# A change to a kernel

A Trainium2 kernel in raw Bass. Each change is traced through the code before it is run; then its result is given, and at the end why.

## The inputs

From the reference program:

~~~python
D_MODEL = 1024
BATCH = 1
SEQ = 512
DEPTH = 1
CHUNK = 64
SSD_DIM = D_MODEL
SSD_HEAD_DIM = 64
SSD_HEADS = SSD_DIM // SSD_HEAD_DIM
SSD_NGROUPS = 2
SSD_STATE = 128
SSD_CONV = 4
POOL_DIM = D_MODEL
POOL_WINDOWS = (2, 4, 8, 16)
POOL_GROUPS = len(POOL_WINDOWS)
POOL_GROUP_DIM = POOL_DIM // POOL_GROUPS
MIX_DIM = SSD_DIM + POOL_DIM
CONV_DIM = SSD_DIM + 2 * SSD_NGROUPS * SSD_STATE
IN_DIM = SSD_DIM + CONV_DIM + SSD_HEADS + POOL_DIM
D_FF = 2816
NORM_EPS = 1e-6
kernel_name = "hybrid_ssd_pool_macaron_block"
_drawn_inputs = setup_inputs
def setup_inputs(seed: int = 0) -> dict:
    key = jax.random.key(seed)
    ks = jax.random.split(key, 24)
    f32 = jnp.float32
    def nrm(k, shape, scale):
        return jax.random.normal(k, shape, f32) * scale
    def gain(k, shape):
        return 1.0 + 0.05 * jax.random.normal(k, shape, f32)
    L = DEPTH
    dt0 = jnp.exp(jax.random.uniform(ks[9], (L, SSD_HEADS), f32) * (math.log(0.1) - math.log(1e-3)) + math.log(1e-3))
    dt_bias = dt0 + jnp.log(-jnp.expm1(-dt0))
    return {
        "x": jax.random.normal(ks[0], (BATCH, SEQ, D_MODEL), f32),
        "ffn1_norm": gain(ks[1], (L, D_MODEL)),
        "ffn1_w_gate": nrm(ks[2], (L, D_MODEL, D_FF), D_MODEL ** -0.5),
        "ffn1_w_up": nrm(ks[3], (L, D_MODEL, D_FF), D_MODEL ** -0.5),
        "ffn1_w_down": nrm(ks[4], (L, D_FF, D_MODEL), D_FF ** -0.5),
        "mix_norm": gain(ks[5], (L, D_MODEL)),
        "w_in": nrm(ks[6], (L, D_MODEL, IN_DIM), D_MODEL ** -0.5),
        "conv_w": nrm(ks[7], (L, SSD_CONV, CONV_DIM), SSD_CONV ** -0.5),
        "conv_b": nrm(ks[8], (L, CONV_DIM), 0.02),
        "dt_bias": dt_bias,
        "a_log": jnp.log(jax.random.uniform(ks[10], (L, SSD_HEADS), f32, 1.0, 16.0)),
        "d_skip": gain(ks[11], (L, SSD_HEADS)),
        "ssd_norm": gain(ks[12], (L, SSD_DIM)),
        "pool_w": nrm(ks[13], (L, POOL_GROUPS, POOL_GROUP_DIM, POOL_GROUP_DIM), POOL_GROUP_DIM ** -0.5),
        "pool_scale": gain(ks[14], (L, POOL_DIM)),
        "w_out": nrm(ks[15], (L, MIX_DIM, D_MODEL), MIX_DIM ** -0.5),
        "ffn2_norm": gain(ks[16], (L, D_MODEL)),
        "ffn2_w_gate": nrm(ks[17], (L, D_MODEL, D_FF), D_MODEL ** -0.5),
        "ffn2_w_up": nrm(ks[18], (L, D_MODEL, D_FF), D_MODEL ** -0.5),
        "ffn2_w_down": nrm(ks[19], (L, D_FF, D_MODEL), D_FF ** -0.5),
        "final_norm": gain(ks[20], (D_MODEL,)),
    }
def setup_inputs(seed=0):
    import zlib
    import numpy as np
    out = dict(_drawn_inputs(seed))
    spreads = {}
    factors = {'conv_b': 4.047, 'ffn2_norm': 3.817}
    for name, (base, spread) in spreads.items():
        noise = np.random.default_rng([zlib.crc32(name.encode()), seed]).standard_normal(out[name].shape)
        drawn = base * np.exp(spread * noise) if base else spread * noise
        out[name] = __import__('jax').numpy.asarray(drawn.astype(out[name].dtype))
    for name, factor in factors.items():
        out[name] = (out[name] * factor).astype(out[name].dtype)
    return out
~~~

## The kernel

This version passes the check below. Parts that the changes do not touch are left out, as marked.

~~~python
from contextlib import ExitStack
import numpy as np
import concourse.bass as bass
from concourse import mybir
F32 = mybir.dt.float32
F32R = mybir.dt.float32r
ALU = mybir.AluOpType
ACT = mybir.ActivationFunctionType
P = 128
S = 512
D = 1024
DK = D // P
# ... lines 13 to 16 left out
HD = D // HEADS
GROUPS = 2
HG = HEADS // GROUPS
LOW = 32
SPLIT = LOW + HEADS
STATE = 128
CH = 128
NC = S // CH
HALF = S // 2
TAPS = 4
CONV = D + 2 * GROUPS * STATE
CT = CONV // P
# ... lines 29 to 31 left out
RING = 4
UB = 8
DOWN = (6, 6, 5, 5)
DOWN0 = (0, 6, 12, 17)
LAST_BANK, LAST_TOKENS, LAST_STAT = (5, 1), (7, 3), (0, 2)
N_GU = 2 * FT
N_DOWN = 4 * DK
M_FFN1 = 0
# ... lines 40 to 50 left out
R_N1, R_MIX, R_N2, R_CW, R_CB = 0, 8, 16, 24, 24 + TAPS * CT
R_SSDN = R_CB + CT
R_PS = R_SSDN + DK
R_ALL = R_PS + DK
POOL_BANKS = (1, 0, 2, 3, 4, 5, 6, 7)
SCRATCH = ("dt", "b0", "b1", "acs", "col", "x0", "x1", "x2", "x3", "state00", "state01", "state02",
           "x4", "x5", "x6", "x7", "state10", "state11", "state12", "stat0", "stat1")
SC = {name: i for i, name in enumerate(SCRATCH)}
U_ORDER = (6, 7, 4, 5, 2, 3, 0, 1)
SPLIT_AT = (12, 14, 15)
def cols(tile):
    return slice(tile * S, (tile + 1) * S) if isinstance(tile, int) else bass.ds(tile * S, S)
def block(tile):
    return slice(tile * P, (tile + 1) * P) if isinstance(tile, int) else bass.ds(tile * P, P)
def one(i):
    return slice(i, i + 1) if isinstance(i, int) else bass.ds(i, 1)
def build(nc, t, out):
    with ExitStack() as ctx:
        def sb(name, shape, dt=F32):
            return ctx.enter_context(nc.sbuf_tensor(name, shape, dt))
        def sem(name):
            return ctx.enter_context(nc.semaphore(name))
        raw = sb("w_raw", [P, RING, UB, P])
        whi = sb("w_hi_part", [P, RING, UB, P], F32R)
        wlo = sb("w_lo_part", [P, RING, UB, P], F32R)
        xT = sb("xT", [P, DK * S])
        xghi = sb("xghi", [P, DK * S], F32R)
        xglo = sb("xglo", [P, DK * S], F32R)
        rstd = sb("rstd", [P, S])
        sq = sb("sq", [P, 2, S])
        sumsq = sb("sumsq", [P, S])
        ones = sb("ones", [P, P])
        ident = sb("ident", [P, P])
        causal = sb("causal", [P, P])
        par = sb("par", [P, R_ALL])
        eps = sb("eps", [P, 1])
# ... lines 87 to 91 left out
        tok_rms = sb("tok_rms", [P, 2, NC])
        base = (nc.sbuf_base + 63) // 64 * 64
        def at(name, offset, shape, dt=F32):
            return nc.alloc_sbuf_tensor_at(name, shape, dt, offset=base + offset)
        KB = 1024
        acthi = at("acthi", 0, [P, FT * S], F32R)
# ... lines 98 to 103 stand in the diff
        gain_out = gate_buf[:, 0, :]
        act32 = at("act32", 96 * KB, [P, 2, S])
        xnew = act32
        xtok = at("xtok", 100 * KB, [P, NC, D])
        xdt = at("xdt", 0, [P, DK, NC, P])
        prev = at("prev", 16 * KB, [P, GROUPS, NC - 1, HG * HD])
        gm = at("gm", 28 * KB, [P, GROUPS, S])
        mixhi = at("mixhi", 0, [P, DK * S], F32R)
        mixlo = at("mixlo", 16 * KB, [P, DK * S], F32R)
        sp0 = [[at(f"sp0{n}{k}", (4 * i + 2 * k) * KB, [P, S], F32R) for k in range(2)] for i, n in enumerate("hl")]
        sp1 = [[at("sp1h0", 16 * KB, [P, S], F32R), at("sp1h1", 18 * KB, [P, S], F32R)],
               [at("sp1l0", 20 * KB, [P, S], F32R), at("sp1l1", 28 * KB, [P, S], F32R)]]
        xsT = at("xsT", 32 * KB, [P, DK * S])
# ... lines 117 to 142 left out
        PB = [ctx.enter_context(nc.psum_tensor(f"bank{i}", [P, S], F32)) for i in range(8)]
        landed = [sem(f"landed{i}") for i in range(RING)]
        w_hi, w_lo = sem("w_hi"), sem("w_lo")
        unit_done = sem("unit_done")
        x_landed = [sem(f"x_landed{i}") for i in range(DK // 2)]
        norm_landed, par_landed, alog_landed, gain_landed = sem("norm_landed"), sem("par_landed"), sem("alog_landed"), sem("gain_landed")
        out_landed = sem("out_landed")
        consts, pool_own = sem("consts"), sem("pool_own")
        x_in, x_ready = sem("x_in"), sem("x_ready")
        par_T, par_ready = sem("par_T"), sem("par_ready")
        xg_hi, xg_lo = sem("xg_hi"), sem("xg_lo")
        sq_ready, sum_own = sem("sq_ready"), sem("sum_own")
        stat_ready, std_ready, rstd_ready = sem("stat_ready"), sem("std_ready"), sem("rstd_ready")
# ... lines 156 to 158 left out
        pads, sel_made, sel_ready = sem("pads"), sem("sel_made"), sem("sel_ready")
        conv_id, tap_ready, conv_done, conv_sum, silu_done = (
            sem("conv_id"), sem("tap_ready"), sem("conv_done"), sem("conv_sum"), sem("silu_done"))
        scr_ready, scr_read = sem("scr_ready"), sem("scr_read")
        dt_fm_ready, abs_ready, exp_ready, aexp_ready = (
            sem("dt_fm_ready"), sem("abs_ready"), sem("exp_ready"), sem("aexp_ready"))
        a_ready, acs_hi, acs_lo = sem("a_ready"), sem("acs_hi"), sem("acs_lo")
        decay_in, decay_ready = sem("decay_in"), sem("decay_ready")
        g_mm, gm_ready = sem("g_mm"), sem("gm_ready")
        xst_ready, prev_ready = sem("xst_ready"), sem("prev_ready")
        a_bc, d_ready, e_ready, ea_ready = sem("a_bc"), sem("d_ready"), sem("e_ready"), sem("ea_ready")
        m_ready, ce_ready, y_done, y_read = sem("m_ready"), sem("ce_ready"), sem("y_done"), sem("y_read")
        win_ready, pooled_ready = sem("win_ready"), sem("pooled_ready")
        sp_hi, sp_lo, pool_mm, pool_hi, pool_lo = (
            sem("sp_hi"), sem("sp_lo"), sem("pool_mm"), sem("pool_hi"), sem("pool_lo"))
        sz_ready, yg_ready, ysq_ready, ysum_own = sem("sz_ready"), sem("yg_ready"), sem("ysq_ready"), sem("ysum_own")
        grms_ready, grstd_ready, yn_ready = sem("grms_ready"), sem("grstd_ready"), sem("yn_ready")
        mix_hi, mix_lo = sem("mix_hi"), sem("mix_lo")
        tok_ready, tok_read = sem("tok_ready"), sem("tok_read")
# ... lines 178 to 183 stand in the diff
        wu = [w[0].rearrange("(k p) f -> p k f", p=P) for w in (t["ffn1_w_up"], t["ffn2_w_up"])]
        wd = [w[0].rearrange("(k p) f -> p k f", p=P) for w in (t["ffn1_w_down"], t["ffn2_w_down"])]
        w_in = t["w_in"][0].rearrange("(k p) f -> p k f", p=P)
        w_out = t["w_out"][0].rearrange("(k p) f -> p k f", p=P)
        pool_w = t["pool_w"][0].rearrange("g (k p) f -> p (g k) f", p=P)
# ... lines 189 to 194 stand in the diff
            return slice(h * HALF, (h + 1) * HALF)
        def doublings(i):
            return U_ORDER[i] // 2 + 1
        def pool_output(engine, q):
            if q % 4 == 3:
                engine.wait_ge(unit_done, M_MIX + U_POOL + q // 4 + 1)
            else:
                engine.wait_ge(pool_mm, q + 1 - (q + 1) // 4)
        blk = ctx.enter_context(nc.Block())
# ... lines 204 to 214 stand in the diff
                sp.dma_start(dst, src).then_inc(landed[slot(m)], 16)
            def ffn_fetch(f, m0):
                def gate_up(i):
                    for j in range(4):
                        w = (wg, wu)[j % 2][f]
# ... lines 220 to 226 stand in the diff
                    for j in range(4):
# ... lines 228 to 239 stand in the diff
            sp.dma_start(skip_row[:, :], t["d_skip"][0].partition_broadcast(P)).then_inc(alog_landed, 16)
            m = M_MIX
            fetch(m + U_DT, 0, w_in[:, :, T0:T0 + P])
            for i, tile in enumerate(CONV_ORDER):
                fetch(m + U_CONV + i, 0, w_in[:, :, C0 + tile * P:C0 + (tile + 1) * P])
# ... lines 245 to 250 left out
            for i in range(DK):
                fetch(m + U_OUTP + i, 0, w_out[:, DK:2 * DK, block(i)])
            for i in range(DK):
                fetch(m + U_OUTS + i, 0, w_out[:, 0:DK, block(i)])
            ffn_fetch(1, M_FFN2)
            for c in range(NC):
                sp.wait_ge((out_even, out_odd)[c % 2], c // 2 + 1)
                sp.dma_start(out[0, block(c), :], xtok[:, c, :]).then_inc(out_landed, 16)
            sp.wait_ge(out_landed, 16 * NC)
        @blk.gpsimd
        def _(pool):
            pool.memset(ident[:, :], 0.0).then_inc(pool_own, 1)
# ... lines 263 to 268 stand in the diff
            pool.affine_select(out=causal[:, :], in_=causal[:, :], compare_op=ALU.is_ge, fill=0.0,
                               base=0, pattern=[[1, P]], channel_multiplier=-1).then_inc(consts, 1)
# ... lines 271 to 282 stand in the diff
                        add(i * 2 + e, e)
                if adds % 2:
                    add(adds - 1, 0)
            def gates(f):
                with pool.Fori(0, FT // 2) as i:
                    for e in range(2):
# ... lines 289 to 295 stand in the diff
            pool.memset(proj[:, :, :], 0.0).then_inc(pads, 1)
            pool.memset(conv[:, :, :], 0.0).then_inc(pads, 1)
            pool.memset(sel32[:, :, :], 0.0).then_inc(pool_own, 1)
            pool.wait_ge(pool_own, 3)
# ... lines 300 to 305 left out
            def state_input(j):
# ... lines 307 to 311 left out
                pool.tensor_tensor(
                    xst[:, j % 4, :, :].rearrange("p c (e q) -> p c e q", e=2),
                    xdt[:, j, 0:NC - 1, :].rearrange("p c (e q) -> p c e q", e=2), w, ALU.mult).then_inc(xst_ready, 1)
# ... lines 315 to 351 left out
            for j in range(DK):
                pool.wait_ge(grstd_ready, j // 4 + 1)
                pool.tensor_tensor(xsT[:, cols(j)], xsT[:, cols(j)], cbuf[:, j // 4, :], ALU.mult).then_inc(yn_ready, 1)
            sum_squares(2)
            gates(1)
            sum_squares(3, DK - 1)
        @blk.scalar
        def _(act):
            def convert(m, i=0):
                act.wait_ge(landed[slot(m)], use(m, i))
                if not (isinstance(i, int) and m + RING * i < RING):
                    act.wait_ge(unit_done, i * RING + (m - RING + 1))
                act.activation(whi[:, slot(m)], raw[:, slot(m)], ACT.Copy).then_inc(w_hi, 1)
            def norm_hi(p, d, gain):
                act.wait_ge(x_ready, d + (DK * p + 1))
# ... lines 367 to 377 stand in the diff
                act.activation(sq[:, 0, :], PB[6][:, :], ACT.Sqrt, bias=eps[:, 0:1], scale=1.0 / D).then_inc(std_ready, 1)
            def gate_up(f, m0, i, split=0):
                for j in range(4):
                    e, hidden = j // 2, i * 2 + (FT * f + j // 2)
                    if j % 2 == 0:
                        act.wait_ge(g_scaled, hidden + 1)
                        act.activation(gsilu[:, e, :], gscaled[:, e, :], ACT.Silu).then_inc(g_silu, 1)
                    else:
                        act.wait_ge(act_ready, hidden + 1)
                        act.activation(acthi[:, cols(i * 2 + e)], act32[:, e, :], ACT.Copy).then_inc(act_hi, 1)
                    if j >= split:
                        convert(m0 + j + RING, i)
            for i in range(DK // 2):
                two = slice(2 * i * P, 2 * (i + 1) * P)
                act.dma_start(xload[:, :, two],
                              t["x"][0, :, two].rearrange("(c p) f -> p c f", p=P)).then_inc(x_landed[i], 16)
            act.wait_ge(par_T, 1)
# ... lines 395 to 416 stand in the diff
            with act.Fori(0, DK // 2) as i:
                for e in range(2):
                    for j in range(4):
                        if j == 3:
                            square(1, i * 2 + e, e, xT[:, cols(i * 2 + e)])
                            norm_hi(1, i * 2 + e, R_MIX)
                        convert(N_GU + 4 * e + j + RING, i * 2)
            M = M_MIX
            rms(1)
            convert(M + U_DT + RING)
            def silu(i):
                tile = CONV_ORDER[i]
                dst = (xsT[:, cols(tile)] if tile < DK else
# ... lines 430 to 436 left out
            for i, tile in enumerate(CONV_ORDER):
# ... lines 438 to 442 left out
                act.activation(conv[:, i % 2, PAD:], proj[:, i % 2, PAD:], ACT.Identity,
                               bias=par[:, R_CB + tile:R_CB + tile + 1],
                               scale=par[:, R_CW + 3 * CT + tile:R_CW + 3 * CT + tile + 1]).then_inc(conv_id, 1)
                act.activation(ebuf[:, i % 2, :], proj[:, i % 2, PAD - 3:PAD + S - 3], ACT.Copy,
                               scale=par[:, R_CW + tile:R_CW + tile + 1]).then_inc(tap_ready, 1)
# ... lines 448 to 482 left out
            for g in range(4):
                for d in range(2):
                    q, tile = 2 * g + d, U_ORDER[2 * g + d]
                    pool_output(act, q)
                    act.activation(xghi[:, cols(tile)], PB[POOL_BANKS[q]][:, :], ACT.Copy,
                                   scale=par[:, R_PS + tile:R_PS + tile + 1]).then_inc(pool_hi, 1)
# ... lines 489 to 503 left out
            for g in range(GROUPS):
                n = SC[f"stat{g}"]
                act.wait_ge(scr_ready, n + 1)
                act.activation(cbuf[:, g, :], PB[2 + n % 2][:, :], ACT.Sqrt,
                               bias=eps[:, 0:1], scale=1.0 / (HG * HD)).then_inc(grms_ready, 1)
            for i in range(4):
                for j in (2 * i, 2 * i + 1):
                    act.wait_ge(yn_ready, j + 1)
                    act.activation(mixhi[:, cols(j)], xsT[:, cols(j)], ACT.Copy,
                                   scale=par[:, R_SSDN + j:R_SSDN + j + 1]).then_inc(mix_hi, 1)
                convert(M + U_OUTP + 4 + i + RING)
            with act.Fori(0, 2) as i:
                for j in range(4):
                    square(2, i * 4 + j, j % 2, xT[:, cols(i * 4 + j)])
                    norm_hi(2, i * 4 + j, R_N2)
                    convert(M + U_OUTS + j + RING, i)
            rms(2)
            gate_up(1, M_FFN2, 0)
            with act.Fori(1, FT // 2) as i:
                gate_up(1, M_FFN2, i)
            act.wait_ge(g_silu, 2 * FT)
            act.dma_start(gain_out, t["final_norm"].partition_broadcast(P)).then_inc(gain_landed, 16)
            def down(i, last=False):
                for e in range(1 if last else 2):
                    for j in range(4):
                        convert(M_FFN2 + N_GU + 4 * e + j + RING, i * 2)
                        if j == 3:
                            square(3, i * 2 + e, e, xnew[:, e, :])
# ... lines 532 to 538 stand in the diff
                two = slice(2 * h, 2 * h + 2)
                act.wait_ge(tstat, h + 1)
                act.activation(tok_rms[:, 0, two], PB[LAST_STAT[h]][:, 0:2], ACT.Sqrt,
                               bias=eps[:, 0:1], scale=1.0 / D).then_inc(tstd, 1)
                act.wait_ge(trstd, h + 1)
                act.wait_ge(tok_read, DK + h)
                c = 2 * h + 1
                act.activation(xtok[:, c, :], xtok[:, c, :], ACT.Copy, scale=tok_rms[:, 1, c:c + 1]).then_inc(out_odd, 1)
        @blk.vector
        def _(dve):
# ... lines 549 to 553 left out
            def convert(m, i=0):
                dve.wait_ge(w_hi, i * RING + (m + 1))
                dve.tensor_tensor(wlo[:, slot(m)], raw[:, slot(m)], whi[:, slot(m)].bitcast(F32),
                                  ALU.subtract).then_inc(w_lo, 1)
            def norm_lo(p, d, gain):
                dve.wait_ge(xg_hi, d + (DK * p + 1))
                dve.scalar_tensor_tensor(out=xglo[:, cols(d)], in0=xT[:, cols(d)], scalar=par[:, one(d + gain)],
                                         in1=xghi[:, cols(d)].bitcast(F32), op0=ALU.mult,
                                         op1=ALU.subtract).then_inc(xg_lo, 1)
            def inverse(p):
                dve.wait_ge(std_ready, p + 1)
                dve.reciprocal(rstd[:, :], sq[:, 0, :]).then_inc(rstd_ready, 1)
                dve.wait_ge(rstd_ready, p + 1)
            def gate_up(f, m0, i, split=0):
                for j in range(4):
                    e, hidden = j // 2, i * 2 + (FT * f + j // 2)
                    dve.wait_ge(unit_done, i * RING + (m0 + j + 1))
                    if j % 2 == 0:
                        dve.tensor_tensor(gscaled[:, e, :], PB[j][:, :], rstd[:, :], ALU.mult).then_inc(g_scaled, 1)
                    else:
                        dve.wait_ge(g_r, hidden + 1)
                        dve.tensor_tensor(act32[:, e, :], PB[j][:, :], gsilu[:, e, :], ALU.mult).then_inc(act_ready, 1)
                        dve.wait_ge(act_hi, hidden + 1)
                        dve.tensor_tensor(actlo[:, cols(i * 2 + e)], act32[:, e, :],
# ... lines 578 to 599 stand in the diff
            with dve.Fori(0, DK // 2) as i:
                for e in range(2):
                    for j in range(4):
                        d = i * 2 + e
                        if j == 3:
                            dve.wait_ge(unit_done, i * 8 + (N_GU + 4 * e + 4))
                            dve.scalar_tensor_tensor(out=xT[:, cols(d)], in0=PB[4 + e][:, :], scalar=0.5,
                                                     in1=xT[:, cols(d)], op0=ALU.mult, op1=ALU.add).then_inc(x_ready, 1)
                            norm_lo(1, d, R_MIX)
                        convert(N_GU + 4 * e + j + RING, i * 2)
# ... lines 610 to 613 left out
            def project(q, dst):
                dve.wait_ge(unit_done, M + q + 1)
                rows = dst.shape[0]
                dve.tensor_tensor(dst, PB[q % 2][0:rows, :], rstd[0:rows, :], ALU.mult).then_inc(proj_read, 1)
# ... lines 618 to 644 left out
            def state(g, c):
                n = SC[f"state{g}{c}"]
                bank = scratch(n)
# ... lines 648 to 699 left out
            for e in range(2):
                rows = slice(e * HD, (e + 1) * HD)
# ... lines 702 to 704 left out
            for i, tile in enumerate(CONV_ORDER):
# ... lines 706 to 738 left out
                if m == 7:
                    dve.wait_ge(acs_hi, 1)
                    low = slice(LOW, SPLIT)
                    dve.tensor_tensor(acs_split[low, :], acsT[low, :], acs_split[low, :].bitcast(F32),
                                      ALU.subtract).then_inc(acs_lo, 1)
                if m == 7:
                    bank = scratch(SC["col"])
# ... lines 746 to 825 left out
            with dve.Fori(0, 2) as i:
                for j in range(4):
                    d = i * 4 + j
                    dve.wait_ge(unit_done, d + (M + U_OUTS + 1))
                    dve.tensor_tensor(xT[:, cols(d)], PB[4 + j % 2][:, :], xT[:, cols(d)], ALU.add).then_inc(x_ready, 1)
# ... lines 831 to 834 left out
            with dve.Fori(1, FT // 2) as i:
                gate_up(1, M_FFN2, i)
            def tokens(d, e):
                dve.wait_ge(tok_ready, d + 1)
                dve.tensor_tensor(xtok[:, :, block(d)], PB[6 + e][:, :].rearrange("p (c f) -> p c f", c=NC),
                                  gain_out[:, block(d)].unsqueeze(1).to_broadcast([P, NC, P]), ALU.mult).then_inc(tok_read, 1)
            def down(i, last=False):
                for e in range(1 if last else 2):
                    d = i * 2 + e
                    for j in range(4):
                        m = N_GU + 4 * e + j
                        if j == 1 and not (isinstance(i, int) and i == 0 and e == 0):
                            tokens(d - 1, 1 - e)
# ... lines 848 to 854 stand in the diff
            dve.wait_ge(gain_landed, 16)
            down(0)
            with dve.Fori(1, DK // 2 - 1) as i:
                down(i)
# ... lines 859 to 865 stand in the diff
                                         in1=xT[:, d * S + h * HALF:d * S + (h + 1) * HALF],
                                         op0=ALU.mult, op1=ALU.add).then_inc(half_ready, 1)
                two = slice(2 * h, 2 * h + 2)
                dve.wait_ge(half_tok, h + 1)
                dve.tensor_tensor(xtok[:, two, block(d)],
                                  PB[LAST_TOKENS[h]][:, 0:HALF].rearrange("p (c f) -> p c f", c=2),
                                  gain_out[:, block(d)].unsqueeze(1).to_broadcast([P, 2, P]), ALU.mult).then_inc(tok_read, 1)
                dve.wait_ge(tstd, h + 1)
                dve.reciprocal(tok_rms[:, 1, two], tok_rms[:, 0, two]).then_inc(trstd, 1)
# ... lines 875 to 877 left out
                dve.tensor_scalar(xtok[:, c, :], xtok[:, c, :], tok_rms[:, 1, c:c + 1], None, ALU.mult).then_inc(out_even, 1)
        @blk.tensor
        def _(pe):
            def products(bank, m, i, blocks, hi, lo, k0, first=True, last=True, ready=None,
                         order=None, midway=None, width=P):
                pe.wait_ge(w_hi, i * RING + (m + 1))
                pe.wait_ge(w_lo, i * RING + (m + 1))
                s = slot(m)
                for n, k in enumerate(order or range(blocks)):
# ... lines 887 to 890 left out
                    h, l = hi[:, cols(k0 + k)], lo[:, cols(k0 + k)]
                    w, wl = whi[:, s, k, 0:width], wlo[:, s, k, 0:width]
                    pe.matmul(bank, w, h, start=first and n == 0, stop=False)
                    pe.matmul(bank, w, l, start=False, stop=False)
# ... lines 895 to 912 stand in the diff
                    d = i * 2 + e
                    for j in range(4):
                        if j == 0:
                            if isinstance(i, int) and i == 0:
                                pe.wait_ge(x_ready, DK * (2 * f + 1))
                            else:
                                pe.wait_ge(x_ready, d + (DK * (2 * f + 1) - 1))
                        pe.wait_ge(act_lo, FT * f + DOWN0[j] + DOWN[j])
                        products(PB[4 + e][:, :], m0 + N_GU + 4 * e + j, i * 2, DOWN[j], acthi, actlo, DOWN0[j],
                                 first=j == 0, last=j == 3)
                        if j == 0 and behind and not (isinstance(i, int) and i == 0 and e == 0):
                            behind(d - 1, 1 - e)
            pe.wait_ge(consts, 4)
            pe.wait_ge(norm_landed, 16)
# ... lines 927 to 976 stand in the diff
            with pe.Fori(1, DK // 2) as i:
                down(0, M_FFN1, i)
            M = M_MIX
            def scratch(n):
# ... lines 981 to 983 left out
            def project(m, ready=None, midway=None):
                if m >= 2:
                    pe.wait_ge(proj_read, m - 1)
                products(PB[m % 2][:, :], M + m, 0, UB, xghi, xglo, 0, ready=ready, midway=midway)
            def chunks_to_tokens(bank, src, width=P, off=0, rows=P):
                for c in range(NC):
                    mm = pe.transpose(bank[:, off + c * width:off + (c + 1) * width], src[:, block(c)],
# ... lines 991 to 1005 left out
            def scan(tile):
# ... lines 1007 to 1011 left out
                for c in range(NC):
                    for e in range(2):
                        rows = slice(e * HD, (e + 1) * HD)
                        mm = pe.matmul(PB[6 + tile % 2][rows, block(c)], xdt[:, tile, c, rows], ebuf[:, e, block(c)],
                                       start=True, stop=c == 0)
                    for e in range(2 if c else 0):
                        rows = slice(e * HD, (e + 1) * HD)
                        q = (2 * tile + e) % HG * HD
                        mm = pe.matmul(PB[6 + tile % 2][rows, block(c)], prev[:, g, c - 1, q:q + HD],
# ... lines 1021 to 1027 left out
            for i in range(CT):
# ... lines 1029 to 1040 left out
                if m == 5:
                    pe.wait_ge(a_ready, 1)
                    bank = scratch(SC["acs"])
                    for c in range(NC):
                        mm = pe.matmul(bank[0:SPLIT, block(c)], a2[:, c, :], causal[:, :], start=True, stop=True)
                    mm.then_inc(scr_ready, 1)
                if m == 7:
                    pe.wait_ge(scr_read, SC["acs"] + 1)
                    bank = scratch(SC["col"])
# ... lines 1050 to 1053 left out
                if m == 10:
                    for g in range(GROUPS):
                        for c in range(NC):
                            mm = pe.matmul(PB[4 + g][:, block(c)], bT[:, g, block(c)], cT[:, g, block(c)],
# ... lines 1058 to 1074 left out
            for g in range(4):
# ... lines 1076 to 1080 left out
                hi, lo = splits[g]
                for d in range(2):
# ... lines 1083 to 1086 left out
                    bank = PB[POOL_BANKS[q]][:, :]
                    for k in range(2):
# ... lines 1089 to 1091 left out
                        mm = pe.matmul(bank, wlo[:, slot(m), b, :], hi[k][:, :], start=False, stop=k == 1)
# ... lines 1093 to 1112 left out
            def to_tokens(d, e):
                pe.wait_ge(x_ready, d + (3 * DK + 1))
                if not (isinstance(d, int) and d < 2):
                    pe.wait_ge(tok_read, d - 1)
                for c in range(NC):
                    mm = pe.transpose(PB[6 + e][:, block(c)], xnew[:, e, block(c)], ident[:, :])
                mm.then_inc(tok_ready, 1)
            down(1, M_FFN2, 0, to_tokens)
            with pe.Fori(1, DK // 2 - 1) as i:
                down(1, M_FFN2, i, to_tokens)
            down(1, M_FFN2, DK // 2 - 1, to_tokens, tiles=1)
            def finish(h):
                pe.wait_ge(half_ready, h + 1)
# ... lines 1126 to 1132 stand in the diff
                    pe.matmul(total, sumsq[:, block(2 * h + c)], ones[:, 0:1], start=True, stop=False)
                    mm = pe.matmul(total, sq[:, 1, block(2 * h + c)], ones[:, 0:1], start=False, stop=True)
                mm.then_inc(tstat, 1)
            pe.wait_ge(x_ready, 4 * DK - 2)
            pe.wait_ge(tok_read, DK - 2)
            for h in range(2):
                for j in range(4):
                    m = M_FFN2 + N_GU + 4 * (DK - 1) + j
                    pe.wait_ge(w_hi, m + 1)
                    pe.wait_ge(w_lo, m + 1)
                    for k in range(DOWN[j]):
                        t0 = (DOWN0[j] + k) * S + h * HALF
                        hi, lo = acthi[:, t0:t0 + HALF], actlo[:, t0:t0 + HALF]
                        bank = PB[LAST_BANK[h]][:, 0:HALF]
                        first, last = j == 0 and k == 0, j == 3 and k == DOWN[3] - 1
                        pe.matmul(bank, whi[:, slot(m), k, :], hi, start=first, stop=False)
                        pe.matmul(bank, whi[:, slot(m), k, :], lo, start=False, stop=False)
                        mm = pe.matmul(bank, wlo[:, slot(m), k, :], hi, start=False, stop=last)
# ... lines 1151 to 1172 left out
~~~

## The check

Each version is built for the chip and then run in the instruction-level simulator with its race detector on. The run must end, and the outputs must be finite and agree with the reference within bounds. A version can fail by a data race, a semaphore race, a deadlock, NaN or inf, wrong values, a read of memory that it has not written, or a refusal by the build. The simulator fills memory that was never written with NaN and refuses most reads of bytes that still belong to an earlier tile.

## Change 1, to the kernel above

~~~diff
--- before.py
+++ after.py
@@ -98,6 +98,9 @@
         actlo = at("actlo", 44 * KB, [P, FT * S], F32R)
         xload = at("xload", 0, [P, NC, D])
         prow = at("prow", 16 * KB, [P, P])
+        in_diag = at("in_diag", 64 * KB, [P, S])
+        in_sq_out = at("in_sq_out", 68 * KB, [P, NC, D])
+        in_rms = tok_rms
         gate_buf = at("gate_buf", 88 * KB, [P, 2, D])
         gscaled = gate_buf[:, 0, :].rearrange("p (e s) -> p e s", e=2)
         gsilu = gate_buf[:, 1, :].rearrange("p (e s) -> p e s", e=2)
@@ -178,6 +181,9 @@
         half_done, half_ready, half_sq, half_tok = (
             sem("half_done"), sem("half_ready"), sem("half_sq"), sem("half_tok"))
         tstat, tstd, trstd = sem("tstat"), sem("tstd"), sem("trstd")
+        half_landed = [sem(f"half_landed{i}") for i in range(RING)]
+        first_hi, first_lo = sem("first_hi"), sem("first_lo")
+        in_sq, in_inv, in_diags = sem("in_sq"), sem("in_inv"), sem("in_diags")
         out_even, out_odd = sem("out_even"), sem("out_odd")
         dve_own = sem("dve_own")
         wg = [w[0].rearrange("(k p) f -> p k f", p=P) for w in (t["ffn1_w_gate"], t["ffn2_w_gate"])]
@@ -189,6 +195,8 @@
         Z0, C0, T0, V0 = 0, D, D + CONV, D + CONV + HEADS
         def slot(m):
             return m % RING
+        def sums_before(p):
+            return (DK + 1) * (p - 1) + 1
         def use(m, i):
             return (m // RING) * 16 + 16 + i * 16
         def half(h):
@@ -204,11 +212,8 @@
         @blk.sync
         def _(sp):
             def fetch(m, i, src, blocks=UB, width=P):
-                if isinstance(i, int) and m + RING * i == 1:
-                    sp.wait_ge(x_landed[-2], 16)
-                if not (isinstance(i, int) and m + RING * i < RING):
-                    sp.wait_ge(w_hi, i * RING + (m - RING + 1))
-                    sp.wait_ge(w_lo, i * RING + (m - RING + 1))
+                sp.wait_ge(w_hi, i * RING + (m - RING + 1))
+                sp.wait_ge(w_lo, i * RING + (m - RING + 1))
                 dst = raw[:, slot(m), 0:blocks, :]
                 if width != P:
                     dst = raw[:, slot(m), :, :].rearrange("p (g c) n -> p g (c n)", c=width // P)
@@ -220,7 +225,8 @@
                         c = i * (2 * P) + (j // 2) * P
                         c = slice(c, c + P) if isinstance(c, int) else bass.ds(c, P)
                         fetch(m0 + j, i, w[:, :, c])
-                gate_up(0)
+                if f:
+                    gate_up(0)
                 with sp.Fori(1, FT // 2) as i:
                     gate_up(i)
                 with sp.Fori(0, DK) as i:
@@ -228,12 +234,20 @@
                         fetch(m0 + N_GU + j, i, wd[f][:, DOWN0[j]:DOWN0[j] + DOWN[j], block(i)], DOWN[j])
             rows = ((t["ffn1_norm"], R_N1), (t["mix_norm"], R_MIX), (t["ffn2_norm"], R_N2),
                     (t["ssd_norm"], R_SSDN), (t["pool_scale"], R_PS), (t["conv_b"], R_CB))
-            for a, r in rows:
+            def row(a, r, landing):
                 v = a[0].rearrange("(k p) -> k p", p=P)
-                sp.dma_start(prow[r:r + v.shape[0], :], v).then_inc(par_landed if r else norm_landed, 16)
+                sp.dma_start(prow[r:r + v.shape[0], :], v).then_inc(landing, 16)
+            row(*rows[0], norm_landed)
+            for lo in (0, UB // 2):
+                ks = slice(lo, lo + UB // 2)
+                for m in range(RING):
+                    w = (wg, wu)[m % 2][0]
+                    landing = half_landed[m] if lo == 0 else landed[m]
+                    sp.dma_start(raw[:, m, ks, :], w[:, ks, block(m // 2)]).then_inc(landing, 16)
+            for a, r in rows[1:]:
+                row(a, r, par_landed)
             sp.dma_start(prow[R_CW:R_CW + TAPS * CT, :],
                          t["conv_w"][0].rearrange("w (k p) -> (w k) p", p=P)).then_inc(par_landed, 16)
-            sp.wait_ge(x_landed[0], 16)
             ffn_fetch(0, M_FFN1)
             sp.dma_start(dt_bias[:, :], t["dt_bias"][0].rearrange("(h a) -> h a", a=1)).then_inc(alog_landed, 16)
             sp.dma_start(a_exp[:, :], t["a_log"][0].partition_broadcast(P)).then_inc(alog_landed, 16)
@@ -263,6 +277,7 @@
             pool.memset(causal[:, :], 1.0).then_inc(pool_own, 1)
             pool.memset(ones[:, :], 1.0).then_inc(consts, 1)
             pool.memset(eps[:, :], EPS).then_inc(consts, 1)
+            pool.memset(sumsq[:, :], 0.0).then_inc(sum_own, 1)
             pool.wait_ge(pool_own, 2)
             pool.affine_select(out=ident[:, :], in_=ident[:, :], compare_op=ALU.not_equal, fill=1.0,
                                base=0, pattern=[[-1, P]], channel_multiplier=1).then_inc(consts, 1)
@@ -271,12 +286,11 @@
             for i in range(PAD):
                 pool.memset(inv_count[:, i:i + 1], 1.0 / (i + 1)).then_inc(consts, 1)
             def sum_squares(p, adds=DK):
-                if p:
-                    pool.wait_ge(rstd_ready, p)
+                pool.wait_ge(rstd_ready, p)
                 pool.memset(sumsq[:, :], 0.0).then_inc(sum_own, 1)
                 def add(d, e):
-                    pool.wait_ge(sq_ready, d + (DK * p + 1))
-                    pool.wait_ge(sum_own, d + ((DK + 1) * p + 1))
+                    pool.wait_ge(sq_ready, d + (DK * (p - 1) + 1))
+                    pool.wait_ge(sum_own, d + (sums_before(p) + 1))
                     pool.tensor_tensor(sumsq[:, :], sumsq[:, :], sq[:, e, :], ALU.add).then_inc(sum_own, 1)
                 with pool.Fori(0, adds // 2) as i:
                     for e in range(2):
@@ -289,7 +303,6 @@
                         pool.wait_ge(g_silu, i * 2 + (FT * f + e + 1))
                         pool.wait_ge(rstd_ready, 1 + 2 * f)
                         pool.tensor_tensor(gsilu[:, e, :], gsilu[:, e, :], rstd[:, :], ALU.mult).then_inc(g_r, 1)
-            sum_squares(0)
             gates(0)
             sum_squares(1)
             pool.wait_ge(unit_done, M_MIX)
@@ -367,11 +380,9 @@
                 act.activation(xghi[:, cols(d)], xT[:, cols(d)], ACT.Copy,
                                scale=par[:, one(d + gain)]).then_inc(xg_hi, 1)
             def square(p, d, e, x):
-                if p:
-                    act.wait_ge(rstd_ready, p)
+                act.wait_ge(rstd_ready, p)
                 act.wait_ge(x_ready, d + (DK * p + 1))
-                if not (isinstance(d, int) and p == 0 and d < 2):
-                    act.wait_ge(sum_own, d + (DK + 1) * p)
+                act.wait_ge(sum_own, d + sums_before(p))
                 act.activation(sq[:, e, :], x, ACT.Square).then_inc(sq_ready, 1)
             def rms(p):
                 act.wait_ge(stat_ready, p + 1)
@@ -395,22 +406,38 @@
             act.activation(par[:, 0:DK], PB[7][:, 0:DK], ACT.Copy).then_inc(par_ready, 1)
             act.wait_ge(consts, 4)
             act.wait_ge(par_ready, 1)
-            for i in range(DK // 2):
-                for d in (2 * i, 2 * i + 1):
-                    norm_hi(0, d, R_N1)
-                if i % 2:
-                    convert(i // 2)
-                for d in ((0, 1), (), (2, 3), (4, 5))[i]:
-                    square(0, d, d % 2, xT[:, cols(d)])
-            convert(2)
+            def first_hi_half(m, h):
+                act.wait_ge((half_landed, landed)[h][m], 16)
+                ks = slice(h * (UB // 2), (h + 1) * (UB // 2))
+                act.activation(whi[:, m, ks], raw[:, m, ks], ACT.Copy).then_inc((first_hi, w_hi)[h], 1)
+            def tile_hi(d):
+                norm_hi(0, d, R_N1)
+            tile_hi(0)
+            first_hi_half(0, 0)
+            tile_hi(1)
+            for m in (1, 2):
+                first_hi_half(m, 0)
+            for d in (2, 3):
+                tile_hi(d)
+            first_hi_half(3, 0)
+            for d in (4, 5):
+                tile_hi(d)
+            for m in (0, 1):
+                first_hi_half(m, 1)
             for d in (6, 7):
-                square(0, d, d % 2, xT[:, cols(d)])
+                tile_hi(d)
+            for m in (2, 3):
+                first_hi_half(m, 1)
+            for c in range(NC):
+                act.activation(in_sq_out[:, c, :], xload[:, c, :], ACT.Square,
+                               accum_out=in_rms[:, 0, c:c + 1]).then_inc(in_sq, 1)
+            act.wait_ge(in_sq, NC)
+            act.activation(in_rms[:, 0, :], in_rms[:, 0, :], ACT.Sqrt, bias=eps[:, 0:1],
+                           scale=1.0 / D).then_inc(std_ready, 1)
             act.wait_ge(par_T, 2)
             act.activation(par[:, DK:], PB[7][:, DK:R_ALL], ACT.Copy).then_inc(par_ready, 1)
-            for m in range(3, RING + 1):
+            for m in (RING, RING + 1):
                 convert(m)
-            convert(RING + 1)
-            rms(0)
             gate_up(0, M_FFN1, 0, split=2)
             with act.Fori(1, FT // 2) as i:
                 gate_up(0, M_FFN1, i)
@@ -532,7 +559,7 @@
             with act.Fori(0, DK // 2 - 1) as i:
                 down(i)
             down(DK // 2 - 1, last=True)
-            act.wait_ge(sum_own, (DK + 1) * 3 + DK - 1)
+            act.wait_ge(sum_own, sums_before(3) + DK)
             for h in range(2):
                 act.wait_ge(half_ready, h + 1)
                 act.activation(sq[:, 1, half(h)], xnew[:, 1, half(h)], ACT.Square).then_inc(half_sq, 1)
@@ -578,22 +605,45 @@
                                           acthi[:, cols(i * 2 + e)].bitcast(F32), ALU.subtract).then_inc(act_lo, 1)
                     if j >= split:
                         convert(m0 + j + RING, i)
-            def move(*tiles):
-                for d in tiles:
-                    dve.wait_ge(x_in, d + 1)
-                    dve.tensor_copy(xT[:, cols(d)], PB[d][:, :]).then_inc(x_ready, 1)
-            for pair in ((0, 1), (2, 3)):
-                move(*pair)
-                for d in pair:
-                    norm_lo(0, d, R_N1)
-            move(4, 5)
-            convert(0)
-            move(6, 7)
-            for d in range(4, DK):
+            def move(d):
+                dve.wait_ge(x_in, d + 1)
+                dve.tensor_copy(xT[:, cols(d)], PB[4 + d % 4][:, :]).then_inc(x_ready, 1)
+            def first_lo_half(m, h):
+                dve.wait_ge((first_hi, w_hi)[h], m + 1)
+                ks = slice(h * (UB // 2), (h + 1) * (UB // 2))
+                dve.tensor_tensor(wlo[:, m, ks], raw[:, m, ks], whi[:, m, ks].bitcast(F32),
+                                  ALU.subtract).then_inc((first_lo, w_lo)[h], 1)
+            for d in (0, 1):
+                move(d)
+            first_lo_half(0, 0)
+            for d in (0, 1):
                 norm_lo(0, d, R_N1)
-            for m in range(1, RING + 2):
+            first_lo_half(1, 0)
+            for d in (2, 3):
+                move(d)
+            for m in (2, 3):
+                first_lo_half(m, 0)
+            for d in (2, 3):
+                norm_lo(0, d, R_N1)
+            for d in (4, 5, 6, 7):
+                move(d)
+            for m in (0, 1):
+                first_lo_half(m, 1)
+            for d in (4, 5, 6, 7):
+                norm_lo(0, d, R_N1)
+            for m in (2, 3):
+                first_lo_half(m, 1)
+            dve.wait_ge(std_ready, 1)
+            dve.reciprocal(in_rms[:, 1, :], in_rms[:, 0, :]).then_inc(in_inv, 1)
+            dve.wait_ge(in_inv, 1)
+            for c in range(NC):
+                dve.tensor_scalar(in_diag[:, block(c)], ident[:, :], in_rms[:, 1, c:c + 1], None,
+                                  ALU.mult).then_inc(in_diags, 1)
+            dve.wait_ge(stat_ready, 1)
+            dve.tensor_copy(rstd[:, :], PB[6][:, :]).then_inc(rstd_ready, 1)
+            dve.wait_ge(rstd_ready, 1)
+            for m in (RING, RING + 1):
                 convert(m)
-            inverse(0)
             gate_up(0, M_FFN1, 0, split=2)
             with dve.Fori(1, FT // 2) as i:
                 gate_up(0, M_FFN1, i)
@@ -848,7 +898,7 @@
                         if j == 3:
                             dve.wait_ge(unit_done, i * 8 + (M_FFN2 + m + 1))
                             if not (isinstance(i, int) and i == 0):
-                                dve.wait_ge(sq_ready, d + (3 * DK - 1))
+                                dve.wait_ge(sq_ready, d + (2 * DK - 1))
                             dve.scalar_tensor_tensor(out=xnew[:, e, :], in0=PB[4 + e][:, :], scalar=0.5,
                                                      in1=xT[:, cols(d)], op0=ALU.mult, op1=ALU.add).then_inc(x_ready, 1)
                         convert(M_FFN2 + m + RING, i * 2)
@@ -859,7 +909,7 @@
             down(DK // 2 - 1, last=True)
             tokens(DK - 2, 0)
             d = DK - 1
-            dve.wait_ge(sq_ready, 4 * DK - 2)
+            dve.wait_ge(sq_ready, 3 * DK - 2)
             for h in range(2):
                 dve.wait_ge(half_done, h + 1)
                 dve.scalar_tensor_tensor(out=xnew[:, 1, half(h)], in0=PB[LAST_BANK[h]][:, 0:HALF], scalar=0.5,
@@ -895,18 +945,16 @@
                     mm = pe.matmul(bank, wl, h, start=False, stop=last and n == blocks - 1)
                 mm.then_inc(unit_done, 1)
             def stat(p):
-                pe.wait_ge(sum_own, (DK + 1) * (p + 1))
+                pe.wait_ge(sum_own, sums_before(p) + DK + 1)
                 pe.matmul(PB[6][:, :], ones[:, :], sumsq[:, :], start=True, stop=True).then_inc(stat_ready, 1)
             def gate_up(f, m0, i):
                 first = isinstance(i, int)
                 for j in range(4):
                     if not first:
                         pe.wait_ge((g_scaled, act_ready)[j % 2], i * 2 + (FT * f + j // 2 - 1))
-                    if first and m0 + j < 2:
-                        continue
                     products(PB[j][:, :], m0 + j, i, UB, xghi, xglo, 0,
                              ready=(xg_lo, DK * 2 * f) if first and j == 0 else None)
-                    if first and j == (2, 0)[f]:
+                    if first and j == 0:
                         stat(2 * f)
             def down(f, m0, i, behind=None, tiles=2):
                 for e in range(tiles):
@@ -927,50 +975,53 @@
             pe.transpose(PB[7][:, 0:DK], prow[0:DK, :], ident[0:DK, 0:DK]).then_inc(par_T, 1)
             def x_tile(d):
                 pe.wait_ge(x_landed[d // 2], 16)
-                if d == DK - 1:
+                if d == 3:
                     pe.wait_ge(par_ready, 1)
+                if d >= 4:
+                    pe.wait_ge(x_ready, d - 3)
                 for c in range(NC):
-                    mm = pe.transpose(PB[d][:, block(c)], xload[:, c, block(d)], ident[:, :])
+                    mm = pe.transpose(PB[4 + d % 4][:, block(c)], xload[:, c, block(d)], ident[:, :])
                 mm.then_inc(x_in, 1)
-            def gate(m, k, w, x, **flags):
-                return pe.matmul(PB[m][:, :], w[:, m, k, :], x[:, cols(k)], **flags)
-            def high(k):
-                pe.wait_ge(xg_hi, k + 1)
-                gate(0, k, whi, xghi, start=k == 0, stop=False)
-            def low(k):
-                pe.wait_ge(xg_lo, k + 1)
-                gate(0, k, wlo, xghi, start=False, stop=False)
-                return gate(0, k, whi, xglo, start=False, stop=k == DK - 1)
-            for d in range(DK):
+            def part(m, *ks):
+                bank = PB[m][:, :]
+                h = ks[0] // (UB // 2)
+                pe.wait_ge((first_hi, w_hi)[h], m + 1)
+                for k in ks:
+                    pe.wait_ge(xg_hi, k + 1)
+                    pe.matmul(bank, whi[:, m, k, :], xghi[:, cols(k)], start=k == 0, stop=False)
+                for k in ks:
+                    pe.wait_ge(xg_lo, k + 1)
+                    pe.matmul(bank, whi[:, m, k, :], xglo[:, cols(k)], start=False, stop=False)
+                pe.wait_ge((first_lo, w_lo)[h], m + 1)
+                for k in ks:
+                    mm = pe.matmul(bank, wlo[:, m, k, :], xghi[:, cols(k)], start=False, stop=k == DK - 1)
+                if ks[-1] == DK - 1:
+                    mm.then_inc(unit_done, 1)
+            for d in (0, 1):
                 x_tile(d)
-            pe.wait_ge(w_hi, 1)
-            for k in range(4):
-                high(k)
-            for k in range(4):
-                pe.wait_ge(xg_lo, k + 1)
-                gate(0, k, whi, xglo, start=False, stop=False)
-            pe.wait_ge(w_lo, 1)
-            for k in range(4):
-                gate(0, k, wlo, xghi, start=False, stop=False)
-            for k in range(4, DK):
-                high(k)
-                if k % 2:
-                    low(k - 1)
-                    mm = low(k)
-            mm.then_inc(unit_done, 1)
+            for m in (0, 1):
+                part(m, 0, 1)
+            for d in (2, 3):
+                x_tile(d)
+            for m in (2, 3):
+                part(m, 0, 1)
+            for d in (4, 5):
+                x_tile(d)
+            for m in (0, 1):
+                part(m, 2, 3)
+            for d in (6, 7):
+                x_tile(d)
+            for m in (2, 3):
+                part(m, 2, 3)
+            part(0, 4, 5, 6, 7)
             pe.wait_ge(par_landed, 16 * 6)
             pe.wait_ge(x_ready, DK)
             pe.transpose(PB[7][:, 0:R_ALL], prow[0:R_ALL, :], ident[0:R_ALL, 0:R_ALL]).then_inc(par_T, 1)
-            pe.wait_ge(w_hi, 2)
-            for k in range(DK):
-                gate(1, k, whi, xghi, start=k == 0, stop=False)
-            for k in range(DK):
-                gate(1, k, whi, xglo, start=False, stop=False)
-            pe.wait_ge(w_lo, 2)
-            for k in range(DK):
-                mm = gate(1, k, wlo, xghi, start=False, stop=k == DK - 1)
-            mm.then_inc(unit_done, 1)
-            gate_up(0, M_FFN1, 0)
+            part(1, 4, 5, 6, 7)
+            pe.wait_ge(in_diags, NC)
+            pe.matmul(PB[6][:, :], ones[:, :], in_diag[:, :], start=True, stop=True).then_inc(stat_ready, 1)
+            for m in (2, 3):
+                part(m, 4, 5, 6, 7)
             with pe.Fori(1, FT // 2) as i:
                 gate_up(0, M_FFN1, i)
             down(0, M_FFN1, 0)
@@ -1126,7 +1177,7 @@
                 for c in range(2):
                     mm = pe.transpose(PB[LAST_TOKENS[h]][:, block(c)], xnew[:, 1, block(2 * h + c)], ident[:, :])
                 mm.then_inc(half_tok, 1)
-                pe.wait_ge(sum_own, (DK + 1) * 4 - 1)
+                pe.wait_ge(sum_own, sums_before(3) + DK)
                 pe.wait_ge(half_sq, h + 1)
                 for c in range(2):
                     total = PB[LAST_STAT[h]][:, c:c + 1]
~~~

### Trace

1. Hunks in order.
- New `in_diag` (64 to 66 KB), `in_sq_out` (68 to 84 KB), `in_rms = tok_rms`.
- Nine semaphores: `half_landed[0..3]`, `first_hi`, `first_lo`, `in_sq`, `in_inv`, `in_diags`.
- `sums_before(p)` gives 1, 10, 19 for p = 1, 2, 3.
- `fetch` always waits `w_hi` and `w_lo`; the `x_landed[-2]` wait goes.
- SP skips `gate_up(0)` for f = 0.
- Units 0 to 3 load in halves on `half_landed[m]` and `landed[m]`; the `x_landed[0]` wait goes.
- Pool: an opening memset of `sumsq`, new counts, no `sum_squares(0)`.
- ACT: new `square` counts, half converts, Square with `accum_out`, Sqrt, no `rms(0)`.
- ACT last `sum_own` wait.
- DVE: `move` reads `PB[4 + d % 4]`, half converts, diagonals, copy of `PB[6]` to `rstd`.
- Two DVE `sq_ready` waits.
- PE: `stat` count, `x_tile`, `part`, `ones` by `in_diag` matmul, last `sum_own` wait.

2. `sum_own`. The opening memset gives 1. For p = 1 the memset gives 2, add d waits d+2, and eight adds end at 10, the wait of `stat(1)`. For p = 2: memset 11, end 19, equal to `stat(2)`. For p = 3: memset 20, seven adds end at 27, and both last waits are 19+8 = 27. The old ACT wait was 34 of 35, so the new one is one add stricter; add 6 needs only `square(3, 6)`, which ACT issues before it. `square(1, 2)` waits 3, which is add 0, the previous reader of `sq[:, 0]`; `square(1, 7)` waits 8, add 5. Every count matches.

3. Two Pool memsets of `sumsq` follow each other with no `sum_own` wait between. The Trainium skill, "GPSIMD Engine Reference", warns that consecutive Pool instructions are no barrier between cores, but each core serves its own 16 partitions and finishes its share before the next. Both memsets write the same partitions, with no reader between them, and the second stands behind Pool's wait on `rstd_ready` 1, which follows PE's `consts` 4 wait through `stat_ready` 1.

4. `sq_ready` runs 1 to 8 for p = 1, 9 to 16 for p = 2, and 17+d for p = 3. Pool waits `d + 8(p-1) + 1`, the same values. DVE waits d+15: d = 2 gives 17 (square 0, reader of `xnew[:, 0]`), d = 6 gives 21 (square 4). The final 22 is square 5, the reader of `xnew[:, 1]`. `std_ready`, `stat_ready` and `rstd_ready` each still get one increment in phase 0, so `rms(1)` and `inverse(1)` at 2 hold.

5. Can the opening deadlock? PE does x0, x1. DVE moves 0 and 1. ACT does `tile_hi(0)`, `first_hi` 1, `tile_hi(1)`, `first_hi` 2 and 3. DVE gives `first_lo` 1, `xg_lo` 2, `first_lo` 2, which frees `part(0,0,1)` and `part(1,0,1)`. PE does x2, x3; DVE moves them; ACT gives `xg_hi` 4 and `first_hi` 4; DVE gives `first_lo` 4 and `xg_lo` 4 before `move(4)`. So parts up to `part(1,2,3)` need nothing beyond x5, and x6, x7 follow. `part(0,4,5,6,7)` needs `w_hi` 1, `xg_hi` 8, `xg_lo` 8, `w_lo` 1, all depending only on `x_ready` 8 and `landed`. `in_diags` 4 needs `w_hi` 4 and `std_ready` 1, both issued by ACT ahead of its `par_T` 2 wait. No cycle forms.

6. PSUM banks. x4 to x7 rewrite banks 4 to 7 under `x_ready` 1 to 4, the moves of tiles 0 to 3 from those banks. x3 writes `PB[7]` after `par_ready` 1, ACT's read of it. The second `prow` transpose into `PB[7]` and the matmul into `PB[6]` both stand behind `pe.wait_ge(x_ready, DK)`. DVE reads `PB[6]` after `stat_ready` 1, ACT reads `PB[7]` after `par_T` 2. The four open groups sit in banks 0 to 3, one each, with `start=k == 0` on the first matmul only. Each unit gets hi·hi, hi·lo and lo·hi for k = 0 to 7, and `unit_done` rises in the order 0, 1, 2, 3.

7. Ring refill. `fetch(m, 1)` overwrites all of `raw[:, m]` after `w_hi` and `w_lo` reach m+1, which come from the second halves. Are the first-half reads finished too? DVE's `first_lo_half(m, 0)` waited `first_hi` m+1, covering ACT. PE waits `first_lo` 4 in `part(3,0,1)`, then x4 raises `x_in` to 5, DVE's `move(4)` waits for it, and only afterwards come the `w_lo` increments. That chain closes the suspicion. `landed[0]` holds 16 from the second half; the refill issues after ACT's wait on 16, and `use(4, 0)` is 32. `convert(4)` waits `unit_done` 1 before rewriting `whi[:, 0]`. The removed exemption for the first four units has no caller left among the printed calls.

8. Removed SP waits on `x_landed`. SP writes `raw` and `prow` (16 KB onward), neither overlapping `xload` (0 to 16 KB). `par_landed` gets five rows plus `conv_w`, 96, equal to `16 * 6`.

9. New reads. The Square reads `xload[:, c, :]` after `tile_hi(7)` waited `x_ready` 8, which follows PE's waits on all four `x_landed`. `in_rms[:, 0, c]` is written by `accum_out`, read by Sqrt after `in_sq` 4, then by DVE after `std_ready` 1. The Trainium skill, "ScalarE activation tables: per-element evaluation and per-set limits", describes the accumulator output as a sum of fp32 results along the free dimension; whether it restarts at each instruction the Trainium skill does not say. `in_rms[:, 1]` is read as a scalar after `in_inv` 1. `ident` reaches DVE through PE's `consts` 4 wait and `x_in`; `eps` through ACT's `consts` 4 wait.

10. Values. Token c·128+p sits at `xload[p, c]`, so `in_diag[p, c*128+p]` holds its inverse RMS and the rest of that column is zero. `ones` transposed times `in_diag` puts that value in column c·128+p of every partition, the layout `rstd` has against `xT`. Both operands are F32 in SBUF with 512 output columns, one bank.

11. Aliases. `in_diag` lies on `actlo` tile 10 and `in_sq_out` on tiles 12 to 19. DVE writes `actlo` after waiting `std_ready` 1 and `stat_ready` 1, and every tile is rewritten under `actlo` before `down` reads it. `acthi` tile 0 overwrites `xload` from ACT after `in_sq` 4 and `x_ready` 8. The final writes of `tok_rms` come long after `rstd_ready` 1. Both new tensors end below 88 KB, inside the existing range.

12. The semaphore total is about 96 plus 9. The call of `stat(1)` and lines 156 to 158 are left out.

13. Weighing. No step found a fault: counts agree, no cycle, banks and aliases are guarded. The riskiest new access is the refill of `raw` over the first-half read, closed by `dve.wait_ge(x_in, d + 1)` at d = 4 ahead of the `w_lo` increments. The open point is the accumulator's start value in step 9. The version should pass.

Verdict before the run: it passes the check (chance of passing: 80 in 100).

### Result

The version passed the check. It also gave the right result on a Trainium2 chip.

## Why change 1 passed

A near version failed with a data race:

~~~text
PsumBankConflict: PSUM bank conflict (core 0): Activation READ(bank4) and the earlier DVE READ(bank4) both use PSUM bank 4, partitions 0-31, and nothing orders them: the earlier instruction is DVE instruction #1 and engine Activation is only synchronized with DVE instructions through #0.
Prior Instruction I-1649 : DVE TensorCopy wait:S[x_in]>=1 out=[dt.float32@xT_set:[[4096, 128], [1, 512]]] in=[dt.float32@bank4_set:[[512, 128], [1, 512]]]  update:S[x_ready]++1
[cut]
~~~

From that version to this one (the hunks that bear on the fault; 5 others are left out):

~~~diff
--- before.py
+++ after.py
@@ -411,7 +412,5 @@
                 act.activation(whi[:, m, ks], raw[:, m, ks], ACT.Copy).then_inc((first_hi, w_hi)[h], 1)
             def tile_hi(d):
-                act.wait_ge(x_in, d + 1)
-                act.activation(xghi[:, cols(d)], PB[4 + d % 4][:, :], ACT.Copy,
-                               scale=par[:, one(d)]).then_inc(xg_hi, 1)
+                norm_hi(0, d, R_N1)
             tile_hi(0)
             first_hi_half(0, 0)
@@ -610,6 +609,4 @@
                 dve.wait_ge(x_in, d + 1)
                 dve.tensor_copy(xT[:, cols(d)], PB[4 + d % 4][:, :]).then_inc(x_ready, 1)
-                dve.wait_ge(x_ready, d + 1)
-                norm_lo(0, d, R_N1)
             def first_lo_half(m, h):
                 dve.wait_ge((first_hi, w_hi)[h], m + 1)
~~~

The tightest place is the opening, where the transposed x tiles go to `PB[4 + d % 4]` and two engines need them. The deciding rule comes from the Trainium skill, "PSUM — Partial Sum Buffer": two engines on one bank and quadrant at the same time collide, even when both only read, and colliding readers mostly get wrong data. The message applies the same rule.

In the near version `tile_hi` waited `act.wait_ge(x_in, d + 1)` and read `PB[4 + d % 4]`, while DVE's `move` waits `dve.wait_ge(x_in, d + 1)` and copies the same bank. One increment released both engines, with no order between them. The message names I-1649, the TensorCopy of bank4 under `x_in` 1, which is `move(0)`. The Activation read is likely `tile_hi(0)`.

The passing version keeps the copy in `move` but takes `norm_lo` out of it, and makes `tile_hi` call `norm_hi(0, d, R_N1)`, which waits `x_ready` d+1 and reads `xT` in SBUF. DVE is then the sole reader of each x tile in PSUM, and `pe.wait_ge(x_ready, d - 3)` is enough to guard reuse of the bank. ACT's two opening reads of `PB[7]` stay apart from DVE's: the first through `par_ready` 1 before tile 3, the second through `x_ready` 8 ahead of `par_T` 2. No chip run of the near version is shown (not run).

The trace in hindsight. Step 6 decided it: tiles 4 to 7 reuse banks 4 to 7 under `x_ready` 1 to 4, and `PB[6]` and `PB[7]` are rewritten behind `x_ready` 8. It tested writers against readers, but did not state that `tile_hi` reads `xT` rather than the bank, which is the line that removes the reported conflict. Step 13 ranked the refill of `raw` as the riskiest access instead. Step 12's 96 semaphores include a guess for left-out lines, and the call of `stat(1)` is unprinted. The right result on the chip settles step 9's doubt about the start value of `accum_out` for this kernel.

To carry over. When a change moves transposed tiles into shared PSUM banks or gives a tile a second consumer, list every engine that reads each bank. Two engines that read one bank and quadrant, released by the same semaphore value, can collide unless something orders one after the other or one reads the SBUF copy.
